# A change to a kernel

A Trainium2 kernel in raw Bass. Each change is traced through the code before it is run; then its result is given, and at the end why.

## The inputs

From the reference program:

~~~python
D_MODEL = 1024
BATCH = 1
SEQ = 512
DEPTH = 1
DEC_BATCH = 8
DEC_SEQ = 1
PAST_LEN = 4096
PAGE_SIZE = 128
D_A = D_MODEL
D_B = D_MODEL
D_C = D_MODEL
K_A = 3
K_B = 31
CHUNK = 128
C_GROUPS = 8
C_HEAD = D_C // C_GROUPS
N_BRANCH = 3
SPLIT_WIDTHS = (D_A, D_A, D_A, D_B, D_B, D_C, D_C, N_BRANCH * D_MODEL)
D_IN_TOTAL = 3 * D_A + 2 * D_B + 2 * D_C + N_BRANCH * D_MODEL
N_EXPERTS = 16
N_EXPERT_GROUPS = 4
EXPERTS_PER_GROUP = N_EXPERTS // N_EXPERT_GROUPS
TOP_K = 2
D_EXPERT = D_MODEL // 2
ALPHA = (2 * DEPTH) ** 0.25
BETA = (8 * DEPTH) ** -0.25
LN_EPS = 1e-5
kernel_name = 'parallel_conv_chunkmlp_moe_decode_step'
_drawn_inputs = setup_inputs
def setup_inputs(seed: int = 0) -> dict:
    key = jax.random.key(seed)
    ks = iter(jax.random.split(key, 40))
    f32 = jnp.float32
    def nrm(shape, scale):
        return jax.random.normal(next(ks), shape, f32) * scale
    return {
        'x_prompt': nrm((BATCH, SEQ, D_MODEL), 1.0),
        'x_sample': nrm((DEC_BATCH, DEC_SEQ, D_MODEL), 1.0),
        'state_conv_a': nrm((DEPTH, DEC_BATCH, K_A - 1, D_A), 1.0),
        'state_conv_b': nrm((DEPTH, DEC_BATCH, K_B - 1, D_B), 1.0),
        'w_in': nrm((DEPTH, D_MODEL, D_IN_TOTAL), D_MODEL ** -0.5),
        'conv_a_w': nrm((DEPTH, K_A, D_A), K_A ** -0.5),
        'w_a_out': nrm((DEPTH, D_A, D_MODEL), BETA * D_A ** -0.5),
        'conv_b_w': nrm((DEPTH, K_B, D_B), K_B ** -0.5),
        'conv_b_bias': nrm((DEPTH, D_B), 0.02),
        'norm_b_g': 1.0 + nrm((DEPTH, D_B), 0.1),
        'norm_b_b': nrm((DEPTH, D_B), 0.02),
        'w_b_out': nrm((DEPTH, D_B, D_MODEL), BETA * D_B ** -0.5),
        'v_norm_g': 1.0 + nrm((DEPTH, D_C), 0.1),
        'v_norm_b': nrm((DEPTH, D_C), 0.02),
        'w_spatial': nrm((DEPTH, C_GROUPS, CHUNK, CHUNK), CHUNK ** -0.5),
        'b_spatial': 1.0 + nrm((DEPTH, C_GROUPS, CHUNK), 0.1),
        'w_c_out': nrm((DEPTH, D_C, D_MODEL), BETA * D_C ** -0.5),
        'w_o': nrm((DEPTH, D_MODEL, D_MODEL), BETA * D_MODEL ** -0.5),
        'ln1_g': 1.0 + nrm((DEPTH, D_MODEL), 0.1),
        'ln1_b': nrm((DEPTH, D_MODEL), 0.02),
        'router_w': nrm((D_MODEL, N_EXPERTS), D_MODEL ** -0.5),
        'router_b': nrm((N_EXPERTS,), 0.01),
        'expert_w_gate': nrm((DEPTH, N_EXPERTS, D_MODEL, D_EXPERT), D_MODEL ** -0.5),
        'expert_w_up': nrm((DEPTH, N_EXPERTS, D_MODEL, D_EXPERT), D_MODEL ** -0.5),
        'expert_w_down': nrm((DEPTH, N_EXPERTS, D_EXPERT, D_MODEL), BETA * D_EXPERT ** -0.5),
        'ln2_g': 1.0 + nrm((DEPTH, D_MODEL), 0.1),
        'ln2_b': nrm((DEPTH, D_MODEL), 0.02),
    }
def setup_inputs(seed=0):
    import zlib
    import numpy as np
    out = dict(_drawn_inputs(seed))
    spreads = {}
    factors = {'norm_b_b': 8.0, 'v_norm_b': 2.778, 'ln2_b': 2.816, 'conv_b_bias': 3.829}
    for name, (base, spread) in spreads.items():
        noise = np.random.default_rng([zlib.crc32(name.encode()), seed]).standard_normal(out[name].shape)
        drawn = base * np.exp(spread * noise) if base else spread * noise
        out[name] = __import__('jax').numpy.asarray(drawn.astype(out[name].dtype))
    for name, factor in factors.items():
        out[name] = (out[name] * factor).astype(out[name].dtype)
    return out
~~~

## The kernel

This version passes the check below. Parts that the changes do not touch are left out, as marked.

~~~python
from contextlib import ExitStack
import concourse.bass as bass
from concourse import mybir
F32 = mybir.dt.float32
F32R = mybir.dt.float32r
BF16 = mybir.dt.bfloat16
I32 = mybir.dt.int32
ALU = mybir.AluOpType
ACT = mybir.ActivationFunctionType
AX = mybir.AxisListType
P = 128
D = 1024
KB = D // P
TP, TS = 512, 8
T = TP + TS
HALF = T // 2
NTB = 5
KA, KC = 3, 31
E, EF = 16, 512
FB = EF // P
# ... lines 21 to 27 stand in the diff
EPS = 1e-5
A_BG, A_CG, A_H, B_VAL, B_GATE, C_U, C_V, G_A, G_B, G_C = (D * i for i in range(10))
# ... lines 30 to 48 left out
    def __init__(self, eng, sem, start=0):
        self.eng, self.sem, self.base, self.n, self.var = eng, sem, start, 0, None
# ... lines 51 to 56 left out
    def wait(self, lag=0):
        self.eng.wait_ge(self.sem, self.value(lag))
    def enter(self, i, per):
        self.outer, self.per, self.var, self.n0 = self.n, per, i * per, self.n
# ... lines 61 to 68 left out
def build(nc, x_prompt, x_sample, state_conv_a, state_conv_b, w_in, conv_a_w, w_a_out, conv_b_w, conv_b_bias,
# ... lines 70 to 82 left out
    with ExitStack() as ctx:
# ... lines 84 to 93 left out
        def place(name, where, shape, dt=F32, plus=0):
            return nc.alloc_sbuf_tensor_at(name, shape, dt, offset=at[where] + plus)
# ... lines 96 to 101 left out
        def sem(name):
            return ctx.enter_context(nc.semaphore(name))
# ... lines 104 to 110 left out
        vt = place("vt", "Q_HI", [P, 4, D])
        sq = place("sq", "Q_LO", [P, KB, T])
        sq_h = place("sq_h", "RING", [P, KB, T])
        tails = place("tails", "Q_LO", [38, 3, D])
        raw = place("raw", "RING", [P, 2, KB, P])
        w_hi = place("w_hi", "RING", [P, 2, KB, P], F32R, plus=2 * D * 4)
        w_lo = place("w_lo", "RING", [P, 2, KB, P], F32R, plus=4 * D * 4)
        x_tok = place("x_tok", "V", [P, 4, D])
        rows = place("rows", "M", [NROWS, D])
        xs_tok = place("xs_tok", "M", [TS, D], plus=D * 4)
        sb_tok = place("sb_tok", "M", [120, 2, D], plus=2 * D * 4)
        ws_nat = place("ws_nat", "CB", [P, KB, P])
        sb_t = place("sb_t", "Q_LO", [P, KB, TS, KC - 1])
        WB = KB * EF * 4
        slot_at = ("P_HI", "X_HI", "Q_HI")
        w_e = {"gate": [place(f"w_gate{i}", r, [P, D * FB]) for i, r in enumerate(slot_at)],
               "up": [place(f"w_up{i}", r, [P, D * FB], plus=WB) for i, r in enumerate(slot_at)],
# ... lines 128 to 136 stand in the diff
        h_back = place("h_back", "Q_HI", [P, NTB, D])
        ln2_rows = place("ln2_rows", "Q_HI", [P, 2, D], plus=NTB * D * 4)
        ev = [sb(f"ev{i}", [P, T]) for i in range(5)]
        b_pad = sb("b_pad", [P, KC - 1 + T])
        a_pad = sb("a_pad", [P, KA - 1 + T])
        acc_b = sb("acc_b", [P, T])
        acc_a = sb("acc_a", [P, T])
        par = sb("par", [P, KB * NROWS])
        bs = sb("bs", [P, KB, P])
        w00 = sb("w00", [P, KB])
        ws_t = sb("ws_t", [P, KB, P])
        ident = sb("ident", [P, P])
        mean_w = sb("mean_w", [P, P])
        tail_b = sb("tail_b", [P, KB, 38])
# ... lines 151 to 154 left out
        std = sb("std", [P, T])
        sums_b = acc_b
        sums = acc_a
# ... lines 158 to 162 left out
        id_cols = sb("id_cols", [P, NTB, 2], BF16)
        probs, oh1, oh2, t1, t2, posm = (place(f"router{i}", "b_pad", [P, NTB, E], plus=i * NTB * E * 4) for i in range(6))
        e_off, c4 = sb("e_off", [P, NTB, E]), sb("c4", [P, NTB, E])
        mb = sb("mb", [P, NTB, E], BF16)
        g_m1, g_m2, g_t, g_best = (sb(f"g{i}", [P, NTB, GROUPS]) for i in range(4))
        s_max, s_sum, s_w1, s_w2, s_ps, s_t, s_slot = (sb(f"s{i}", [P, NTB]) for i in range(7))
        slot_a, slot_b = sb("slot_a", [P, NTB], I32), sb("slot_b", [P, NTB], I32)
        ids = sb("ids", [C, 2], I32)
# ... lines 171 to 183 stand in the diff
        agg = sb("agg", [P, 2, 4])
        assert cursor[0] <= nc.sbuf_usable_end - 64, (cursor[0], nc.sbuf_usable_end)
        pr = [ctx.enter_context(nc.psum_tensor(f"pr{i}", [P, 2, 512], F32)) for i in range(2)]
        work = [ctx.enter_context(nc.psum_tensor(f"work{i}", [P, 2, 512], F32)) for i in range(2)]
# ... lines 188 to 224 left out
        y_in = [sem(f"y_in{b}") for b in range(NTB)]
# ... lines 226 to 228 left out
        MATRICES = ("gate", "up", "down")
        class Pass:
            def __init__(self, tag):
                self.onehot_ready, self.ids_mm, self.ids_ready = sem(tag + "onehot"), sem(tag + "ids_mm"), sem(tag + "ids_ready")
                self.gathered = sem(tag + "gathered")
                self.turned, self.hs_hi_ready, self.hs_lo_ready = sem(tag + "turned"), sem(tag + "hs_hi"), sem(tag + "hs_lo")
                self.landed = {k: [sem(tag + f"{k}_in{i}") for i in range(3)] for k in MATRICES}
                self.hi = {k: sem(tag + f"{k}_hi") for k in MATRICES}
# ... lines 237 to 244 stand in the diff
        READ = {"rows": (setup_done, 1), "xs": (x_split, KB + 1), "sb0": (setup_done, 2), "sb1": (setup_done, 3),
                "ws0": (setup_done, 4), "ws1": (setup_done, 5), "meanV": (centred, 1), "varV": (std_ready, 1),
# ... lines 247 to 250 left out
        READ.update({f"ht{b}": (h_tok_ready, b + 1) for b in range(NTB)})
# ... lines 252 to 256 left out
            return eng.value_load(count_i[0:1, 0:1], min_val=0, max_val=T)
        def each_tile(eng, step):
# ... lines 259 to 269 stand in the diff
            sp.dma_start(xs_tok[:], x_sample[:, 0, :]).then_inc(x_in, 16)
            def load(slot, n, view, col):
                sp.wait_ge(w_split, n * 2 + 2)
                sp.sem_inc(loads_begun, 1)
                sp.dma_start(raw[:, slot], view[:, :, bass.ds(col, P)]).then_inc(raw_in[slot], 16)
# ... lines 275 to 277 left out
            def pairs(n0, gate, out_v):
                with sp.Fori(0, KB) as o:
                    load(0, o * 2 + n0, in_v, o * P + gate)
# ... lines 281 to 291 left out
            views = {"gate": (gate_v, KB), "up": (up_v, KB), "down": (down_v, FB)}
            def expert_load(ps, s, e, kind):
# ... lines 294 to 314 stand in the diff
                    n = P if b < 4 else TS
                    sp.wait_ge(h_tok_ready, b + 1)
                    sp.dma_start(h_rows[b * P:b * P + n, :], h_tok[b][:]).then_inc(h_stored, 16)
            early = [(e, kind) for e in (0, 1) for kind in MATRICES][:4]
            for i in range(KB):
                load(i % 2, N_WO + i, o_v, i * P)
                if i % 2 and i // 2 < len(early):
                    e, kind = early[i // 2]
# ... lines 323 to 326 left out
                    expert_load(first, e, e, kind)
            expert_load(first, 1, 1, "up")
            sp.wait_ge(proj_done, 2 + N_END)
            expert_load(first, 2, 2, "gate")
            expert_load(first, 2, 2, "up")
            expert_load(first, 1, 1, "down")
            h_out()
            expert_load(first, 2, 2, "down")
            sp.sem_inc(first.stored, 16)
            expert_pass(first, 0, 0)
# ... lines 337 to 342 left out
            with sp.If(n_max > C):
                store(first, E - 1, E - 1, 0)
                sp.wait_ge(first.stored, 16 * (E + 1))
                sp.sem_inc(further.stored, 16)
# ... lines 347 to 352 left out
                sp.wait_ge(further.stored, 16 * (E * (PASSES - 1) + 1))
                load_back()
            with sp.Else():
                load_back()
                store(first, E - 1, E - 1, 0)
                sp.wait_ge(first.stored, 16 * (E + 1))
                sp.nop()
            sp.sem_inc(y_read, 1)
# ... lines 361 to 370 left out
        def _(pool):
            chain = Tally(pool, pool_chain)
            pool.sem_inc(w_split, 4)
# ... lines 374 to 383 left out
            def lower(slot, n):
                for h in range(2):
                    k = slice(h * KB // 2, (h + 1) * KB // 2)
                    pool.wait_ge(w_rounded, n * 2 + (h + 1))
                    pool.tensor_tensor(w_lo[:, slot, k], raw[:, slot, k], w_hi[:, slot, k].bitcast(F32), ALU.subtract).then_inc(w_split, 1)
# ... lines 389 to 396 left out
            pool.iota(id_cols[:, :, 0], pattern=[[P, NTB]], base=0, channel_multiplier=0, allow_small_or_imprecise_dtypes=True)
            pool.iota(id_cols[:, :, 1], pattern=[[0, NTB]], base=0, channel_multiplier=1, allow_small_or_imprecise_dtypes=True)
            pool.iota(e_off[:], pattern=[[0, NTB], [C, E]], base=0, channel_multiplier=0, allow_small_or_imprecise_dtypes=True)
            pool.iota(c4[:].rearrange("p b (g i) -> p (b g) i", i=PER_GROUP), pattern=[[0, NTB * GROUPS], [-1, PER_GROUP]],
# ... lines 401 to 407 left out
            def gather(ps, m, t):
                pool.wait_ge(ps.ids_ready, t + 2)
                pool.wait_ge(ps.turned, t + 1)
# ... lines 411 to 437 stand in the diff
            def finish(table):
                pool.wait_ge(y_read, 1)
                pool.wait_ge(slots_ready, 2)
                def fetch(b):
                    n = P if b < 4 else TS
                    for dst, slot in ((y_a, slot_a), (y_b, slot_b)):
                        pool.indirect_dma_start(out=dst[0:n, b, :], out_offset=None, in_=table,
                                                in_offset=bass.IndirectOffsetOnAxis(ap=slot[0:n, b:b + 1], axis=0)).then_inc(y_in[b], 16)
                for b in range(NTB):
                    fetch(b)
                for b in range(NTB):
# ... lines 449 to 452 left out
            with pool.If(n_max > C):
                with pool.Fori(0, PASSES - 1) as q:
                    expert_pass(further, q * E)
# ... lines 456 to 459 left out
        def _(act):
            act.sem_inc(evacuated, 2)
# ... lines 462 to 467 left out
            act.dma_start(bs[:], b_spatial[0].partition_broadcast(P)).then_inc(spatial_in, 16)
# ... lines 469 to 472 left out
            def round_w(slot, use, n):
                act.wait_ge(raw_in[slot], use * 16 + 16)
                act.wait_ge(proj_done, n + 1)
                for h in range(2):
                    k = slice(h * KB // 2, (h + 1) * KB // 2)
                    act.activation(w_hi[:, slot, k], raw[:, slot, k], ACT.Copy).then_inc(w_rounded, 1)
# ... lines 479 to 481 left out
            def halves(ap):
                return ap.rearrange("p (h t) -> p h t", h=2)
            for j in range(KB):
                act.wait_ge(x_turned, j + 1)
                act.activation(x_hi[:, j, 0:TP], pr[j // 2 % 2][:, j % 2, :], ACT.Copy).then_inc(x_rounded, 1)
            act.wait_ge(round_done, DONE["xs"])
            act.activation(x_hi[:, :, TP:T], work[TILE["xs"]][:, 0, 0:KB * TS].rearrange("p (k s) -> p k s", s=TS),
                           ACT.Copy).then_inc(x_rounded, 1)
# ... lines 490 to 516 left out
            def singles(n0, m0, count, last=False):
# ... lines 518 to 523 left out
                if last:
                    for s in range(2):
# ... lines 526 to 529 left out
                        evacuate(n, pr[s], halves(ev[2 * s][:]))
            def root(name, k):
# ... lines 532 to 534 left out
                act.activation(halves(std[:]), work[TILE[name]][:, :, 0:HALF], ACT.Sqrt, bias=eps_t[:, 0:1]).then_inc(std_ready, 1)
# ... lines 536 to 540 left out
            for c in range(4):
                act.wait_ge(round_done, DONE[f"vt{c}"])
                act.activation(vt[:, c, :].rearrange("p (h t) -> p h t", h=2), work[TILE[f"vt{c}"]][:], ACT.Copy).then_inc(vt_ready, 1)
            for i, (name, k) in enumerate((("tailB", 38), ("tailA", 10), ("tailV", 8))):
                act.wait_ge(round_done, DONE[name])
                act.activation(tails[0:k, i, :].rearrange("p (h t) -> p h t", h=2), work[TILE[name]][0:k], ACT.Copy).then_inc(tails_ready, 1)
# ... lines 547 to 551 left out
            act.dma_start(new_v_sample[0, :, 0, :], tails[0:8, 2, :]).then_inc(tails_out, 16)
            singles(N_U, 8, 8)
# ... lines 554 to 571 stand in the diff
                               bias=par[:, k * NROWS + R_L1B:k * NROWS + R_L1B + 1]).then_inc(h_ready, 1)
            act.wait_ge(lg_turned, 1)
            act.activation(lg[0:E, :].rearrange("p (h t) -> p h t", h=2), work[TILE["logits"]][0:E, :, 0:HALF], ACT.Copy).then_inc(lg_ready, 1)
            act.wait_ge(logits_ready, 1)
            act.activation(probs[:], probs[:], ACT.Exp).then_inc(exp_ready, 1)
            for b in range(NTB):
                n = P if b < 4 else TS
                act.wait_ge(round_done, DONE[f"ht{b}"])
# ... lines 580 to 625 stand in the diff
                act.nop()
            with act.Else():
                act.nop()
            for b in range(NTB):
# ... lines 630 to 637 left out
        def _(pe):
            pe.sem_inc(proj_done, 2)
            pe.wait_ge(const_ready, 1)
            pe.wait_ge(x_in, 32)
            for j in range(KB):
                if j >= 4:
                    pe.wait_ge(x_split, j - 3)
                for b in range(4):
                    mm = pe.transpose(pr[j // 2 % 2][:, j % 2, b * P:(b + 1) * P], x_tok[:, b, j * P:(j + 1) * P], ident[:])
                mm.then_inc(x_turned, 1)
            pe.wait_ge(rows_in, 160)
            for k in range(KB):
                mm = pe.transpose(work[1][:, 0, k * NROWS:(k + 1) * NROWS], rows[:, k * P:(k + 1) * P], ident[0:NROWS, 0:NROWS])
            mm.then_inc(round_done, 1)
            for k in range(KB):
                mm = pe.transpose(work[0][:, 0, k * TS:(k + 1) * TS], xs_tok[:, k * P:(k + 1) * P], ident[0:TS, 0:TS])
# ... lines 654 to 746 left out
            for k in range(KB):
                pe.wait_ge(h_ready, k + 1)
                for h in range(2):
                    mm = pe.matmul(work[TILE["logits"]][0:E, h, 0:HALF], rw[:, k, :], m[:, k, h * HALF:(h + 1) * HALF],
# ... lines 751 to 753 left out
            for b in range(NTB):
                n = P if b < 4 else TS
                mm = pe.transpose(work[TILE["logits"]][0:n, 0, b * E:(b + 1) * E], lg[0:E, b * P:b * P + n], ident[0:E, 0:E])
            mm.then_inc(round_done, 1)
            for b in range(NTB):
                n = P if b < 4 else TS
                work_wait(pe, f"ht{b}")
                for k in range(KB):
                    mm = pe.transpose(work[TILE[f"ht{b}"]][0:n, k // 4, k % 4 * P:(k % 4 + 1) * P], m[:, k, b * P:b * P + n], ident[:])
# ... lines 763 to 766 left out
            for b in range(NTB):
                mm = pe.matmul(work[0][:, 0, b * E:(b + 1) * E], tri[:], mb[:, b, :], start=True, stop=(b == 0))
                for c in range(b):
                    mm = pe.matmul(work[0][:, 0, b * E:(b + 1) * E], ones_b[:], mb[:, c, :], start=False, stop=(c == b - 1))
            for b in range(NTB):
                mm = pe.matmul(work[0][:, 0, NTB * E:(NTB + 1) * E], ones_b[:], mb[:, b, :], start=(b == 0), stop=(b == NTB - 1))
            mm.then_inc(round_done, 1)
            def find_ids(ps, t):
# ... lines 775 to 839 stand in the diff
                    pe.wait_ge(further.y_ready, q * E + (E + 1))
# ... lines 841 to 845 left out
        def _(dve):
            chain = Tally(dve, dve_chain)
            last = [chain]
            def do(ins, tally=chain):
                tally.inc(ins)
                last[0] = tally
            def settle():
                last[0].wait()
            gates = Tally(dve, gated, 3)
            dve.sem_inc(gated, 3)
# ... lines 856 to 865 left out
            do(dve.memset(b_pad[:, 0:KC - 1], 0.0))
# ... lines 867 to 936 left out
            def centre(name, z):
                dve.wait_ge(round_done, DONE[name])
                for h in range(2):
                    part = z[:, :, h * HALF:(h + 1) * HALF]
# ... lines 941 to 957 left out
            def merge(n0, o, b, how):
                dve.wait_ge(evacuated, o * 2 + (n0 + 1 + 3))
                gate, prod = ev[2 * b], ev[2 * b + 1]
# ... lines 961 to 1057 left out
            def step(ins, tally=chain):
                do(ins, tally)
                settle()
# ... lines 1061 to 1079 left out
            step(dve.scalar_tensor_tensor(probs[:], oh1[:], -2.0, probs[:], ALU.mult, ALU.add))
            first_of(grp(probs), flat(g_m2), grp(oh2), flat(g_t), PER_GROUP)
            step(dve.tensor_tensor(g_t[:], g_m1[:], g_m2[:], ALU.add))
# ... lines 1083 to 1086 left out
            do(dve.tensor_tensor(mb[:, 0:4, :], oh1[:, 0:4, :], oh2[:, 0:4, :], ALU.add))
            do(dve.tensor_tensor(mb[0:TS, 4, :], oh1[0:TS, 4, :], oh2[0:TS, 4, :], ALU.add), to_mb)
            do(dve.tensor_tensor(g_m1[:], g_m1[:], g_best[:], ALU.mult))
            step(dve.tensor_tensor(g_m2[:], g_m2[:], g_best[:], ALU.mult))
            do(dve.tensor_reduce(s_w1[:], g_m1[:], AX.X, ALU.add))
            step(dve.tensor_reduce(s_w2[:], g_m2[:], AX.X, ALU.add))
            step(dve.tensor_tensor(s_sum[:], s_w1[:], s_w2[:], ALU.add))
# ... lines 1094 to 1099 left out
            do(dve.tensor_copy(pos[:], work[0][:, 0, 0:NTB * E].rearrange("p (b e) -> p b e", e=E)))
            step(dve.tensor_reduce(s_ps[:, 0:1], work[0][:, 0, NTB * E:(NTB + 1) * E], AX.X, ALU.max))
            do(dve.tensor_copy(count_i[:], s_ps[:, 0:1]), to_count)
            step(dve.tensor_tensor(posm[:], pos[:], mb[:], ALU.mult))
            step(dve.scalar_tensor_tensor(posm[:], mb[:], -1.0, posm[:], ALU.add, ALU.add))
            def mark(ps, e):
                dve.tensor_tensor(onehot[:], rep(iota, 1, NTB), posm[:, :, bass.ds(e, 1)].to_broadcast([P, NTB, C]),
                                  ALU.is_equal).then_inc(ps.onehot_ready, 1)
# ... lines 1108 to 1162 stand in the diff
                do(dve.tensor_tensor(t2[:], oh[:], e_off[:], ALU.mult))
                do(dve.tensor_tensor(probs[:], oh[:], pos[:], ALU.mult))
                settle()
                do(dve.tensor_reduce(s_slot[:], t2[:], AX.X, ALU.add))
                step(dve.tensor_reduce(s_ps[:], probs[:], AX.X, ALU.add))
                step(dve.tensor_tensor(s_slot[:], s_slot[:], s_ps[:], ALU.add))
                for k in range(1, PASSES):
                    step(dve.tensor_scalar(s_t[:], s_ps[:], float(k * C), float(E * C - C), ALU.is_ge, ALU.mult))
                    step(dve.tensor_tensor(s_slot[:], s_slot[:], s_t[:], ALU.add))
                step(dve.tensor_copy(out[:], s_slot[:]), to_slots)
# ... lines 1173 to 1179 stand in the diff
                    dve.wait_ge(more_posm, q + 1)
                    expert_pass(further, q * E)
# ... lines 1182 to 1185 left out
            def combine(b):
# ... lines 1187 to 1191 left out
                step(dve.scalar_tensor_tensor(a, a, s_w1[0:n, b:b + 1], h_back[0:n, b, :], ALU.mult, ALU.add))
                step(dve.scalar_tensor_tensor(a, y_b[0:n, b, :], s_w2[0:n, b:b + 1], a, ALU.mult, ALU.add))
# ... lines 1194 to 1200 left out
            def shift(b):
                n, s = P if b < 4 else TS, b % 2
                dve.wait_ge(fin_g, b + 1)
                do(dve.tensor_tensor(fin[0:n, b, :], fin[0:n, b, :], ln2_rows[0:n, 1, :], ALU.add), to_fin)
            last[0] = chain
# ... lines 1206 to 1230 left out
~~~

## The check

Each version is built for the chip and then run in the instruction-level simulator with its race detector on. The run must end, and the outputs must be finite and agree with the reference within bounds. A version can fail by a data race, a semaphore race, a deadlock, NaN or inf, wrong values, a read of memory that it has not written, or a refusal by the build. The simulator fills memory that was never written with NaN and refuses most reads of bytes that still belong to an earlier tile.

## Change 1, to the kernel above

~~~diff
--- before.py
+++ after.py
@@ -21,7 +21,9 @@
 GROUPS, PER_GROUP = 4, 4
 CH = 4
 CW = D * FB // CH
-BY_POOL = {"gate": (1, 3), "up": (1,), "down": (1,)}
+BY_POOL = {"gate": (1, 3), "up": (1, 3), "down": (1,)}
+RING_AT = {"gate": (0, 1, 2, 3), "up": (4, 5, 0, 1), "down": (2, 3, 4, 5), "last": (0, 1, 2, 3)}
+N_RING = 6
 C = 96
 PASSES = -(-T // C)
 ALPHA = 2.0 ** 0.25
@@ -128,9 +130,7 @@
                "down": [place(f"w_down{i}", r, [P, D * FB], plus=2 * WB) for i, r in enumerate(slot_at)]}
         w_e_lo = {kind: [place(f"w_{kind}_lo{i}", r, [P, D * FB], F32R, plus=j * WB) for i, r in enumerate(slot_at)]
                   for j, kind in enumerate(("gate", "up", "down"))}
-        ring = place("ring", "RING", [P, CH, CW], F32R)
-        hs = place("hs", "RING", [C, D], plus=4 * D * 4)
-        y_out = place("y_out", "RING", [C, D], plus=5 * D * 4)
+        ring = place("ring", "RING", [P, N_RING, CW], F32R)
         y_a = place("y_a", "X_HI", [P, NTB, D])
         y_b = place("y_b", "X_HI", [P, NTB, D], plus=NTB * D * 4)
         fin = place("fin", "Q_HI", [P, NTB, D], plus=(NTB + 2) * D * 4)
@@ -171,13 +171,14 @@
         count_i = sb("count_i", [P, 1], I32)
         h_tok = [place("h_tok0", "RING", [P, D], plus=4 * D * 4), place("h_tok1", "RING", [P, D], plus=5 * D * 4),
                  place("h_tok2", "bs", [P, D]), place("h_tok3", "ws_t", [P, D]), place("h_tok4", "ev0", [TS, D])]
-        hs_hi = place("hs_hi", "ev0", [P, 2, KB, C], F32R)
-        hs_lo = place("hs_lo", "bs", [P, 2, KB, C], F32R)
-        silu = place("silu", "ev3", [C, EF])
-        u = place("u", "acc_b", [C, EF])
+        hs_x = [place("hs_x0", "ev0", [P, KB, 2, C], F32R), place("hs_x1", "bs", [P, KB, 2, C], F32R)]
+        hs = place("hs", "tail_b", [C, D])
+        silu = place("silu", "ev3", [P, FB, C])
         u_hi = place("u_hi", "ev4", [P, FB, C], F32R, plus=C * 4)
-        u_lo = place("u_lo", "acc_a", [P, FB, C], F32R)
-        onehot = place("onehot", "std", [P, NTB, C], BF16)
+        y_out = place("y_out", "b_pad", [C, D], plus=6 * NTB * E * 4)
+        u = place("u", "b_pad", [P, FB, C], plus=6 * NTB * E * 4 + D * 4)
+        u_lo = place("u_lo", "b_pad", [P, FB, C], F32R, plus=6 * NTB * E * 4 + D * 4 + FB * C * 4)
+        onehot = place("onehot", "b_pad", [P, NTB, C], BF16, plus=6 * NTB * E * 4 + D * 4 + 2 * FB * C * 4)
         iota = ev[4][:, 0:C]
         lg = ev[3]
         stats = sb("stats", [P, 2, 2, 6])
@@ -237,8 +238,8 @@
                 self.lo_dve = {k: sem(tag + f"{k}_lo_dve") for k in MATRICES}
                 self.lo_pool = {k: sem(tag + f"{k}_lo_pool") for k in MATRICES}
                 self.done = {k: sem(tag + f"{k}_done") for k in MATRICES}
-                self.silu_ready, self.u_ready, self.y_ready = sem(tag + "silu"), sem(tag + "u"), sem(tag + "y_ready")
-                self.u_turned, self.u_hi_ready, self.u_lo_ready = sem(tag + "u_turned"), sem(tag + "u_hi"), sem(tag + "u_lo")
+                self.gate_summed, self.silu_ready, self.up_summed = sem(tag + "gate_summed"), sem(tag + "silu"), sem(tag + "up_summed")
+                self.u_ready, self.u_hi_ready, self.u_lo_ready, self.y_ready = sem(tag + "u"), sem(tag + "u_hi"), sem(tag + "u_lo"), sem(tag + "y_ready")
                 self.stored = sem(tag + "stored")
         first, further = Pass("first_"), Pass("more_")
         block = ctx.enter_context(nc.Block())
@@ -259,11 +260,28 @@
             step(0, 0, 0)
             with eng.Fori(0, 2) as i:
                 for m in range(1, 7):
-                    step(i * 6 + m, m, i * 2 + m // 3)
+                    step(i * 6 + m, m, i * 2)
             for e in (13, 14, 15):
-                step(e, e, e // 3)
+                step(e, e, 0)
         def chunk(kind, slot, i, of=w_e):
-            return of[kind][slot][:, i * CW:(i + 1) * CW]
+            whole = of[kind][slot][:]
+            if kind == "down":
+                return whole[:, i * CW:(i + 1) * CW].rearrange("p (k f) -> p k f", f=P)
+            return whole.rearrange("p (k f) -> p k f", f=EF)[:, :, i * P:(i + 1) * P]
+        def rounded(kind, i, last=False):
+            return ring[:, RING_AT["last" if last else kind][i]].rearrange("p (k f) -> p k f", f=P)
+        def halves_of(t):
+            return t[:, :, 0:4 * C].rearrange("p b (j h t) -> p b j t h", j=2, h=2)
+        def by_bank(t):
+            return t[:].rearrange("p (b j) t -> p b j t", b=2)
+        def before_chunk(ps, kind, i, t, last=False):
+            if last:
+                return (ps.done["up"], t * CH + CH) if i < 2 else (ps.done["down"], t * CH + i - 1)
+            if kind == "gate":
+                return (ps.done["up"], (t - 1) * CH + i + 3) if i < 2 else (ps.done["down"], (t - 1) * CH + i - 1)
+            if kind == "up":
+                return (ps.done["down"], (t - 1) * CH + i + 3) if i < 2 else (ps.done["gate"], t * CH + i - 1)
+            return (ps.done["gate"], (t + 1) * CH + i + 3) if i < 2 else (ps.done["up"], (t + 1) * CH + i - 1)
         @block.sync
         def _(sp):
             sp.dma_start(x_tok[:], x_prompt[0].rearrange("(b p) n -> p b n", p=P)).then_inc(x_in, 16)
@@ -294,21 +312,20 @@
                 view, k = views[kind]
                 sp.dma_start(w_e[kind][s][:].rearrange("p (k n) -> p k n", k=k), view[:, bass.ds(e * k, k), :]).then_inc(ps.landed[kind][s], 16)
             def reload(ps, s, e, kind, t):
-                sp.wait_ge(ps.done[kind], t * CH + CH)
+                sp.wait_ge(ps.done[kind], t * CH + (2 * CH if kind == "down" else CH))
                 expert_load(ps, s, e + 3, kind)
             def store(ps, e, t, row0):
                 sp.wait_ge(ps.y_ready, t + 2)
                 sp.dma_start(y_rows[bass.ds(e * C + row0, C), :], y_out[:]).then_inc(ps.stored, 16)
             def expert_pass(ps, row0, n0):
-                def step(e, m, third):
+                def step(e, m, i2):
                     if m <= 12:
                         reload(ps, m % 3, e, "gate", e + n0)
+                        reload(ps, m % 3, e, "up", e + n0)
                     if m:
                         if m <= 13:
                             reload(ps, (m - 1) % 3, e - 1, "down", e + n0 - 1)
                         store(ps, e - 1, e + n0 - 1, row0)
-                    if m <= 12:
-                        reload(ps, m % 3, e, "up", e + n0)
                 each_tile(sp, step)
             def h_out():
                 for b in range(NTB):
@@ -411,27 +428,28 @@
                 pool.sem_inc(gathers_begun, 1)
                 pool.indirect_dma_start(out=hs[:], out_offset=None, in_=h_rows,
                                         in_offset=bass.IndirectOffsetOnAxis(ap=ids[:, m % 2:m % 2 + 1], axis=0)).then_inc(ps.gathered, 16)
-            def low_parts(ps, kind, s, t):
+            def low_parts(ps, kind, s, t, last=False):
                 for i in BY_POOL[kind]:
                     pool.wait_ge(ps.hi[kind], t * CH + (i + 1))
-                    pool.tensor_tensor(chunk(kind, s, i, w_e_lo), chunk(kind, s, i), ring[:, i].bitcast(F32), ALU.subtract).then_inc(ps.lo_pool[kind], 1)
+                    pool.tensor_tensor(chunk(kind, s, i, w_e_lo), chunk(kind, s, i), rounded(kind, i, last).bitcast(F32),
+                                       ALU.subtract).then_inc(ps.lo_pool[kind], 1)
             def expert_pass(ps, n0):
                 gather(ps, 0, n0)
-                def step(e, m, third):
+                if ps is further:
+                    low_parts(ps, "gate", 0, n0)
+                def step(e, m, i2):
                     t = e + n0
-                    if m or ps is further:
-                        low_parts(ps, "gate", m % 3, t)
                     if m == 0:
                         gather(ps, 1, t + 1)
-                        low_parts(ps, "up", 0, t)
-                    else:
+                    low_parts(ps, "up", m % 3, t)
+                    if m:
                         low_parts(ps, "down", (m - 1) % 3, t - 1)
                     if m <= 13:
                         gather(ps, m, t + 2)
-                    if m:
-                        low_parts(ps, "up", m % 3, t)
+                    if m < 15:
+                        low_parts(ps, "gate", (m + 1) % 3, t + 1)
                 each_tile(pool, step)
-                low_parts(ps, "down", 0, n0 + (E - 1))
+                low_parts(ps, "down", 0, n0 + (E - 1), last=True)
             low_parts(first, "gate", 0, 0)
             pool.wait_ge(h_stored, 16 * NTB)
             expert_pass(first, 0)
@@ -554,18 +572,17 @@
             gate_pairs(N_GC, 16, 8, with_b=True)
             gate_pairs(N_GB, 24, 8)
             singles(N_WO, 32, 8, last=True)
-            def rounded_parts(ps, kind, s, use, t, before=None, chunks=range(CH)):
+            def rounded_parts(ps, kind, s, use, t, free=(), last=False):
                 act.wait_ge(ps.landed[kind][s], use * 16 + 16)
-                for i in chunks:
-                    if before:
-                        prev, tp = before
-                        act.wait_ge(ps.done[prev], tp * CH + (i + 1))
-                    act.activation(ring[:, i], chunk(kind, s, i), ACT.Copy).then_inc(ps.hi[kind], 1)
+                for i in range(CH):
+                    if i not in free:
+                        act.wait_ge(*before_chunk(ps, kind, i, t, last))
+                    act.activation(rounded(kind, i, last), chunk(kind, s, i), ACT.Copy).then_inc(ps.hi[kind], 1)
             for k in range(KB):
                 act.wait_ge(h_centred, k + 1)
                 act.activation(sq_h[:, k, :], m[:, k, :], ACT.Square).then_inc(sq_h_ready, 1)
             root("varH", 2)
-            rounded_parts(first, "gate", 0, 0, 0)
+            rounded_parts(first, "gate", 0, 0, 0, free=range(CH))
             for k in range(KB):
                 act.wait_ge(h_white, k + 1)
                 act.activation(m[:, k, :], m[:, k, :], ACT.Identity, scale=par[:, k * NROWS + R_L1G:k * NROWS + R_L1G + 1],
@@ -580,46 +597,40 @@
                 act.activation(h_tok[b][:].rearrange("p (h t) -> p h t", h=2), work[TILE[f"ht{b}"]][0:n], ACT.Copy).then_inc(h_tok_ready, 1)
             def tokens_in(ps, m, t):
                 act.wait_ge(ps.turned, t + 2)
-                act.activation(hs_hi[:, m % 2].rearrange("p (h k) t -> p h (k t)", h=2), work[0][:, :, 0:KB // 2 * C], ACT.Copy).then_inc(ps.hs_hi_ready, 1)
-            def u_in(ps, t):
-                act.wait_ge(ps.u_turned, t + 1)
-                act.activation(u_hi[:].rearrange("p f t -> p (f t)"), pr[1][:, 0, 0:FB * C], ACT.Copy).then_inc(ps.u_hi_ready, 1)
+                act.activation(hs_x[m % 2][:, :, 0, :].rearrange("p (h k) t -> p h k t", h=2),
+                               work[0][:, :, 0:KB // 2 * C].rearrange("p h (k t) -> p h k t", t=C), ACT.Copy).then_inc(ps.hs_hi_ready, 1)
+            def gate_silu(ps, t):
+                act.wait_ge(ps.gate_summed, t + 2)
+                act.activation(silu[:], silu[:], ACT.Silu).then_inc(ps.silu_ready, 1)
             def rows_out(ps, t):
-                act.wait_ge(ps.done["down"], t * CH + CH)
+                act.wait_ge(ps.done["down"], t * CH + 2 * CH)
                 act.wait_ge(ps.stored, t * 16 + 16)
                 act.activation(y_out[:].rearrange("p (h n) -> p h n", h=2), work[1][0:C], ACT.Copy).then_inc(ps.y_ready, 1)
             def expert_pass(ps, n0, uses):
-                def step(e, m, third):
-                    t, s, last_s = e + n0, m % 3, (m - 1) % 3
-                    third_before = third - 1 if m % 3 == 0 else third
-                    if m or ps is further:
-                        rounded_parts(ps, "gate", s, third + uses[s], t, before=("up", t - 1) if m else None)
+                if ps is further:
+                    act.wait_ge(ps.done["down"], n0 * CH + CH)
+                    rounded_parts(ps, "gate", 0, uses[0], n0, free=range(CH))
+                def step(e, m, i2):
+                    t, s, last_s, next_s = e + n0, m % 3, (m - 1) % 3, (m + 1) % 3
                     if m == 0:
                         tokens_in(ps, 0, t)
-                        rounded_parts(ps, "up", s, uses[s], t, before=("gate", t))
-                    else:
-                        use = third_before + uses[last_s]
-                        rounded_parts(ps, "down", last_s, use, t - 1, before=("gate", t), chunks=range(CH - 1))
-                        u_in(ps, t - 1)
-                        rounded_parts(ps, "down", last_s, use, t - 1, before=("gate", t), chunks=(CH - 1,))
+                    rounded_parts(ps, "up", s, i2 + m // 3 + uses[s], t, free=() if m else (0, 1))
                     if m < 15:
                         tokens_in(ps, m + 1, t + 1)
-                    act.wait_ge(ps.done["gate"], t * CH + CH)
-                    act.wait_ge(ps.u_ready, t + 1)
-                    act.activation(silu[:], pr[0][0:C, 0, :], ACT.Silu).then_inc(ps.silu_ready, 1)
+                    gate_silu(ps, t)
                     if m:
-                        rounded_parts(ps, "up", s, third + uses[s], t, before=("down", t - 1))
+                        rounded_parts(ps, "down", last_s, i2 + (m - 1) // 3 + uses[last_s], t - 1)
+                    if m < 15:
+                        rounded_parts(ps, "gate", next_s, i2 + (m + 1) // 3 + uses[next_s], t + 1)
+                    if m:
                         rows_out(ps, t - 1)
                 each_tile(act, step)
-                rounded_parts(ps, "down", 0, uses[0] + 5, n0 + (E - 1), before=("up", n0 + (E - 1)))
-                u_in(ps, n0 + (E - 1))
+                rounded_parts(ps, "down", 0, uses[0] + 5, n0 + (E - 1), last=True)
                 rows_out(ps, n0 + (E - 1))
-            act.sem_inc(first.silu_ready, 1)
             act.sem_inc(first.y_ready, 1)
             expert_pass(first, 0, (0, 0, 0))
             n_max = further_passes(act)
             with act.If(n_max > C):
-                act.sem_inc(further.silu_ready, 1)
                 act.sem_inc(further.y_ready, 1)
                 with act.Fori(0, PASSES - 1) as q:
                     expert_pass(further, q * E, (q * 6, q * 5, q * 5))
@@ -775,65 +786,72 @@
                 pe.wait_ge(ps.onehot_ready, t + 1)
                 pe.wait_ge(ps.ids_ready, t + 1)
                 for b in range(NTB):
-                    mm = pe.matmul(pr[1][0:C, 1, 0:2], onehot[:, b, :], id_cols[:, b, :], start=(b == 0), stop=(b == NTB - 1))
+                    mm = pe.matmul(pr[0][0:C, 1, 448:450], onehot[:, b, :], id_cols[:, b, :], start=(b == 0), stop=(b == NTB - 1))
                 mm.then_inc(ps.ids_mm, 1)
             def turn(ps, t):
                 pe.wait_ge(ps.gathered, t * 16 + 16)
                 for k in range(KB):
                     mm = pe.transpose(work[0][:, k // 4, k % 4 * C:(k % 4 + 1) * C], hs[:, k * P:(k + 1) * P], ident[0:C, 0:C])
                 mm.then_inc(ps.turned, 1)
-            def product(ps, kind, s, t, hi, lo, out, halves):
-                k_of = CW // (halves * 512)
+            def low_wait(ps, kind, i, t):
+                by_pool = i in BY_POOL[kind]
+                mine = BY_POOL[kind] if by_pool else [j for j in range(CH) if j not in BY_POOL[kind]]
+                pe.wait_ge((ps.lo_pool if by_pool else ps.lo_dve)[kind], t * len(mine) + (list(mine).index(i) + 1))
+            def into(ps, kind, s, t, x, out):
                 for i in range(CH):
-                    by_pool = i in BY_POOL[kind]
-                    mine = BY_POOL[kind] if by_pool else [j for j in range(CH) if j not in BY_POOL[kind]]
-                    pe.wait_ge((ps.lo_pool if by_pool else ps.lo_dve)[kind], t * len(mine) + (list(mine).index(i) + 1))
-                    w_lo_i, w_hi_i = chunk(kind, s, i, w_e_lo), ring[:, i]
-                    for kk in range(k_of):
-                        k = i * k_of + kk
-                        for h in range(halves):
-                            cols = slice(kk * 512 * halves + h * 512, kk * 512 * halves + (h + 1) * 512)
-                            for x, w in ((hi, w_hi_i), (hi, w_lo_i), (lo, w_hi_i)):
-                                mm = pe.matmul(out(h), x[:, k, :], w[:, cols], start=(k == 0 and x is hi and w is w_hi_i),
-                                               stop=(k == k_of * CH - 1 and x is lo))
+                    low_wait(ps, kind, i, t)
+                    hi_w, lo_w = rounded(kind, i), chunk(kind, s, i, w_e_lo)
+                    cols = i % 2 * 2 * C
+                    both, first_half = out[:, i // 2, cols:cols + 2 * C], out[:, i // 2, cols:cols + C]
+                    for k in range(KB):
+                        if k < KB - 1:
+                            pe.matmul(both, hi_w[:, k, :], x[:, k].rearrange("p h t -> p (h t)"), start=(k == 0), stop=False)
+                            pe.matmul(first_half, lo_w[:, k, :], x[:, k, 0, :], start=False, stop=False)
+                        else:
+                            pe.matmul(first_half, lo_w[:, k, :], x[:, k, 0, :], start=False, stop=False)
+                            mm = pe.matmul(both, hi_w[:, k, :], x[:, k].rearrange("p h t -> p (h t)"), start=False, stop=True)
                     mm.then_inc(ps.done[kind], 1)
-            def down(ps, s, t):
+            def down(ps, s, t, last=False):
                 pe.wait_ge(ps.u_lo_ready, t + 1)
                 pe.wait_ge(ps.y_ready, t + 1)
-                product(ps, "down", s, t, u_hi, u_lo, lambda h: work[1][0:C, h, :], 2)
-            def turn_u(ps, t):
-                pe.wait_ge(ps.u_ready, t + 2)
-                for f in range(FB):
-                    mm = pe.transpose(pr[1][:, 0, f * C:(f + 1) * C], u[:, f * P:(f + 1) * P], ident[0:C, 0:C])
-                mm.then_inc(ps.u_turned, 1)
+                for i in range(CH):
+                    low_wait(ps, "down", i, t)
+                    hi_w, lo_w = (v.rearrange("p k f -> p (k f)") for v in (rounded("down", i, last), chunk("down", s, i, w_e_lo)))
+                    for h in range(2):
+                        cols = slice(h * 512, (h + 1) * 512)
+                        for x, w in ((u_hi, hi_w), (u_hi, lo_w), (u_lo, hi_w)):
+                            mm = pe.matmul(work[1][0:C, h, :], x[:, i, :], w[:, cols], start=(i == 0 and x is u_hi and w is hi_w),
+                                           stop=(i == CH - 1 and x is u_lo))
+                    mm.then_inc(ps.done["down"], 1)
             def expert_pass(ps, n0):
                 find_ids(ps, n0)
                 find_ids(ps, n0 + 1)
                 turn(ps, n0)
-                def step(e, m, third):
+                def step(e, m, i2):
                     t, s = e + n0, m % 3
-                    x_hi_t, x_lo_t = hs_hi[:, m % 2], hs_lo[:, m % 2]
                     pe.wait_ge(ps.hs_lo_ready, t + 1)
-                    pe.wait_ge(ps.silu_ready, t + 1)
-                    product(ps, "gate", s, t, x_hi_t, x_lo_t, lambda h: pr[0][0:C, 0, :], 1)
+                    pe.wait_ge(ps.gate_summed, t + 1)
+                    pe.wait_ge(ps.ids_ready, t + (3 if m < 15 else 2))
+                    into(ps, "gate", s, t, hs_x[m % 2], pr[0])
+                    if m < 15:
+                        turn(ps, t + 1)
+                    pe.wait_ge(ps.up_summed, t + 1)
+                    into(ps, "up", s, t, hs_x[m % 2], pr[1])
+                    pe.wait_ge(ps.gate_summed, t + 2)
                     if m <= 13:
                         find_ids(ps, t + 2)
                     if m:
-                        turn_u(ps, t - 1)
-                    if m < 15:
-                        turn(ps, t + 1)
-                    if m:
                         down(ps, (m - 1) % 3, t - 1)
-                    product(ps, "up", s, t, x_hi_t, x_lo_t, lambda h: pr[0][0:C, 1, :], 1)
                 each_tile(pe, step)
-                turn_u(ps, n0 + (E - 1))
-                down(ps, 0, n0 + (E - 1))
+                down(ps, 0, n0 + (E - 1), last=True)
             pe.sem_inc(first.turned, 1)
+            pe.sem_inc(first.done["down"], CH)
             pe.wait_ge(h_tok_ready, NTB)
             expert_pass(first, 0)
             n_max = further_passes(pe)
             with pe.If(n_max > C):
                 pe.sem_inc(further.turned, 1)
+                pe.sem_inc(further.done["down"], CH)
                 pe.wait_ge(first.y_ready, E + 1)
                 with pe.Fori(0, PASSES - 1) as q:
                     expert_pass(further, q * E)
@@ -1108,55 +1126,64 @@
             def take_ids(ps, m, t):
                 dve.wait_ge(ps.ids_mm, t + 1)
                 with nc.allow_low_precision(reason="whole numbers"):
-                    dve.tensor_reduce(ids[:, m % 2:m % 2 + 1], pr[1][0:C, 1, 0:2], AX.X, ALU.add).then_inc(ps.ids_ready, 1)
-            def low_parts(ps, kind, s, t, chunks=range(CH)):
+                    dve.tensor_reduce(ids[:, m % 2:m % 2 + 1], pr[0][0:C, 1, 448:450], AX.X, ALU.add).then_inc(ps.ids_ready, 1)
+            def low_parts(ps, kind, s, t, last=False, chunks=range(CH)):
                 for i in chunks:
                     if i not in BY_POOL[kind]:
                         dve.wait_ge(ps.hi[kind], t * CH + (i + 1))
-                        dve.tensor_tensor(chunk(kind, s, i, w_e_lo), chunk(kind, s, i), ring[:, i].bitcast(F32), ALU.subtract).then_inc(ps.lo_dve[kind], 1)
+                        dve.tensor_tensor(chunk(kind, s, i, w_e_lo), chunk(kind, s, i), rounded(kind, i, last).bitcast(F32),
+                                          ALU.subtract).then_inc(ps.lo_dve[kind], 1)
             def tokens_low(ps, m, t):
                 dve.wait_ge(ps.hs_hi_ready, t + 1)
-                part = lambda x: x[:, m % 2].rearrange("p (h k) t -> p h (k t)", h=2)
-                dve.tensor_tensor(part(hs_lo), work[0][:, :, 0:KB // 2 * C], part(hs_hi).bitcast(F32), ALU.subtract).then_inc(ps.hs_lo_ready, 1)
+                part = lambda h: hs_x[m % 2][:, :, h, :].rearrange("p (h k) t -> p h k t", h=2)
+                dve.tensor_tensor(part(1), work[0][:, :, 0:KB // 2 * C].rearrange("p h (k t) -> p h k t", t=C), part(0).bitcast(F32),
+                                  ALU.subtract).then_inc(ps.hs_lo_ready, 1)
+            def gate_sum(ps, t):
+                dve.wait_ge(ps.done["gate"], t * CH + CH)
+                dve.tensor_reduce(by_bank(silu), halves_of(pr[0]), AX.X, ALU.add).then_inc(ps.gate_summed, 1)
             def gated_product(ps, t):
-                dve.wait_ge(ps.silu_ready, t + 2)
                 dve.wait_ge(ps.done["up"], t * CH + CH)
-                dve.tensor_tensor(u[:], silu[:], pr[0][0:C, 1, :], ALU.mult).then_inc(ps.u_ready, 1)
-            def u_low(ps, t):
+                dve.tensor_reduce(by_bank(u), halves_of(pr[1]), AX.X, ALU.add).then_inc(ps.up_summed, 1)
+                dve.wait_ge(ps.silu_ready, t + 1)
+                dve.wait_ge(ps.up_summed, t + 2)
+                dve.tensor_tensor(u[:], u[:], silu[:], ALU.mult).then_inc(ps.u_ready, 1)
+            def u_parts(ps, t):
+                dve.wait_ge(ps.u_ready, t + 1)
+                dve.wait_ge(ps.done["down"], t * CH + CH)
+                dve.tensor_copy(u_hi[:], u[:]).then_inc(ps.u_hi_ready, 1)
                 dve.wait_ge(ps.u_hi_ready, t + 1)
-                dve.tensor_tensor(u_lo[:].rearrange("p f t -> p (f t)"), pr[1][:, 0, 0:FB * C],
-                                  u_hi[:].rearrange("p f t -> p (f t)").bitcast(F32), ALU.subtract).then_inc(ps.u_lo_ready, 1)
+                dve.tensor_tensor(u_lo[:], u[:], u_hi[:].bitcast(F32), ALU.subtract).then_inc(ps.u_lo_ready, 1)
             def expert_pass(ps, n0):
                 mark(ps, 0)
                 take_ids(ps, 0, n0)
                 mark(ps, 1)
                 take_ids(ps, 1, n0 + 1)
-                def step(e, m, third):
+                low_parts(ps, "gate", 0, n0)
+                def step(e, m, i2):
                     t = e + n0
-                    low_parts(ps, "gate", m % 3, t)
-                    if m:
-                        gated_product(ps, t - 1)
+                    if m == 0:
+                        tokens_low(ps, 0, t)
                     if m <= 13:
                         mark(ps, e + 2)
+                    low_parts(ps, "up", m % 3, t)
+                    gate_sum(ps, t)
                     if m:
-                        low_parts(ps, "down", (m - 1) % 3, t - 1, range(CH - 1))
-                        u_low(ps, t - 1)
-                        low_parts(ps, "down", (m - 1) % 3, t - 1, (CH - 1,))
-                    else:
-                        tokens_low(ps, 0, t)
-                        low_parts(ps, "up", 0, t)
+                        low_parts(ps, "down", (m - 1) % 3, t - 1, chunks=(0,))
+                    if m < 15:
+                        tokens_low(ps, m + 1, t + 1)
+                    if m:
+                        low_parts(ps, "down", (m - 1) % 3, t - 1, chunks=range(1, CH))
+                    gated_product(ps, t)
                     if m <= 13:
                         take_ids(ps, m, t + 2)
                     if m < 15:
-                        tokens_low(ps, m + 1, t + 1)
-                    if m:
-                        low_parts(ps, "up", m % 3, t)
+                        low_parts(ps, "gate", (m + 1) % 3, t + 1)
+                    u_parts(ps, t)
                 each_tile(dve, step)
-                gated_product(ps, n0 + (E - 1))
-                low_parts(ps, "down", 0, n0 + (E - 1))
-                u_low(ps, n0 + (E - 1))
+                low_parts(ps, "down", 0, n0 + (E - 1), last=True)
             dve.sem_inc(first.ids_ready, 1)
-            dve.sem_inc(first.u_ready, 1)
+            dve.sem_inc(first.gate_summed, 1)
+            dve.sem_inc(first.up_summed, 1)
             dve.wait_ge(const_ready, 4)
             expert_pass(first, 0)
             for oh, out in ((oh1, slot_a), (oh2, slot_b)):
@@ -1173,7 +1200,8 @@
             n_max = further_passes(dve)
             with dve.If(n_max > C):
                 dve.sem_inc(further.ids_ready, 1)
-                dve.sem_inc(further.u_ready, 1)
+                dve.sem_inc(further.gate_summed, 1)
+                dve.sem_inc(further.up_summed, 1)
                 dve.wait_ge(first.y_ready, E + 1)
                 with dve.Fori(0, PASSES - 1) as q:
                     dve.tensor_scalar(posm[:], posm[:], -float(C), None, ALU.add).then_inc(more_posm, 1)
~~~

### Trace

1. Hunks in order.
   - Constants: `BY_POOL["up"]` becomes (1, 3); `RING_AT` and `N_RING = 6` are new.
   - Placement: `ring` [P,6,CW]; `hs` moves to `tail_b`; `hs_x0/1` replace `hs_hi/hs_lo`; `silu` and `u` become [P,FB,C]; `y_out`, `u`, `u_lo`, `onehot` start 1920 bytes into `b_pad`.
   - Semaphores: `gate_summed` and `up_summed` added, `u_turned` removed.
   - Helpers: `each_tile` passes `i*2`; `chunk`, `rounded`, `before_chunk`.
   - SP: reload order and the `down` count.
   - Pool, ACT, PE, DVE: new order; gate and up are computed transposed into `pr[0]` and `pr[1]`; ids move to `pr[0]` bank 1, columns 448:450; `done["down"]` starts at 4.

2. Chunk shapes. CW = 1024. A gate/up chunk is [P,8,128] with row step 512; a down chunk is one 1024-wide row viewed as 8 by 128. `rounded` is [P,8,128]. `w_e_lo` shares addresses with `w_e`, so the subtraction is in place with identical patterns. Each low part waits for `hi`, which follows ACT's read. This closes.

3. Loop indices. For e = 7 (i = 1, m = 1): use 2+0 = 2 = 7//3. For e = 12: 2+2 = 4. The next gate, e+1 = 13: 2+7//3 = 4 = 13//3. The tail uses i2 = 0 with full m. Slots by m%3 and m%2 agree because 6 divides by both.

4. Does every ring write follow its last reader? ACT's order is up(t), down(t-1), gate(t+1).
   - up(t) chunk 0 takes slot 4, last held by down(t-2) chunk 2: finished count 4+4(t-2)+3 = 4(t-1)+3, the helper's value. Chunk 2 takes slot 0 from gate(t) chunk 0: 4t+1, equal.
   - down(t-1) chunk 0 takes slot 2 from gate(t) chunk 2: 4t+3, equal. Chunk 2 takes slot 4 from up(t) chunk 0: 4t+1, equal.
   - gate(t+1) chunk 0 takes slot 0 from up(t) chunk 2: 4t+3. Chunk 2 takes slot 2 from down(t-1) chunk 0: 4+4(t-1)+1 = 4t+1. Equal.
   - Last down(15): slots 0 and 1 wait for up count 64; slots 2 and 3 wait for 61 and 62, the two down(14) chunks.

5. The first trip has no down. gate(1) chunk 2 asks down count 1, already met by the initial 4, while slot 2 holds gate(0). `gate_silu(ps, 0)` earlier on ACT waits `gate_summed` 2, set after gate count 4. up(1) chunk 0 asks 3, also already met, with slot 4 holding up(0); gate(1) chunk 1 already waited for up count 4. Both hold. In a further pass ACT first waits for `n0*CH+CH`, meaning every earlier down of the further passes.

6. Slots 4 and 5 lie on `h_tok0` and `h_tok1`. up(0) chunks 0 and 1 wait for nothing in the ring. They follow `tokens_in(ps, 0, t)`, needing `turned` 2, hence `gathered`, hence Pool's `h_stored` 80. The token stores have landed.

7. Space. `b_pad` 2200, `a_pad` 2088, `acc_b` and `acc_a` 2080 each: 8448 bytes. `y_out` covers 1920 to 6016, `u` to 7552, `u_lo` to 9088, `onehot` to 10048. The tail enters `par`, 32*NROWS bytes, followed by `bs`, where `hs_x1` lives. NROWS is not printed; clearing `bs` needs about 50 rows. The printed inputs with D columns give 3+31+7 = 41, and the 16 rows of `state_conv_a` would give 57, matching ten DMAs in `rows_in` 160; then, with each region rounded up to 32 bytes, `par` ends at 10304. This is inferred. `par` is read for LN1 before `h_ready`, before routing and `mark`. The routers end at 1920.

8. `hs` needs 4096 bytes from `tail_b` (1216). Lines 151 to 154 and then `std` (2080) follow. The deciding lines are left out: whether something live stands there or just after `std` cannot be settled. The visible residents are dead by the gather. `hs_x0` needs 6144 of the 6240 bytes of ev0 to ev2; `u_hi` ends at 1920 of 2080 in ev4.

9. PSUM flags. In `into`, two chunks share a bank, columns 0:192 and 192:384. Chunk 1's start clears the bank's bits after chunk 0 is complete. Inside a chunk, `both` starts and `first_half` adds where bits are set. The Trainium skill's PSUM page says a start clears bits, not data, so finished sums stay. The ids start in `pr[0]` bank 1 comes after `gate_summed` t+2, so DVE has read the sums. The next gate waits `ids_ready` t+3: at m = 0 it is n0+3; at m = 14, 17; at m = 15 the need is also 17. These counts match.

10. Arithmetic. The moving block holds high and low tokens. The first half receives w_hi*x_hi + w_lo*x_hi, the second w_hi*x_lo; reducing over h adds them. Feature block f = i = 2b+j matches `by_bank`. The reduction reads P by (2,2,96,2), four free dims; the Trainium skill's SBUF page describes a 4-D operand layout. The down product uses `x[:, i, :]` against row block i, correct for [P,FB,C]. VectorE reads one PSUM operand at a time.

11. Operand reuse on DVE. `gated_product` waits `up_summed` t+2 after its own reduction (initial 1). `u_parts` waits `u_ready` t+1 and `u_hi_ready` t+1. u_hi/u_lo overwrite only after down count 4t+4, which is down(t-1). Does the reduction into `u` at t overtake `u_parts(t-1)` reading `u`? It waits for up(t), and PE needed `lo_dve` up(t), a later DVE instruction than that read on a strict FIFO. `silu` is rewritten after `u_ready` was waited for.

12. Tokens. `tokens_in(t+1)` waits `turned` t+3, set after PE finished up(t-1), the last reader of that half. `turn(t+1)` follows `hs_lo_ready` t+1, so both readers of `work[0]` are finished, and DVE's read waits for ACT's.

13. Deadlock walk, middle t. PE gate(t), turn(t+1), up(t), ids(t+2), down(t-1). ACT's down chunk 2 needs up(t) chunk 0, which PE reaches with `up_summed` t+1 from the previous trip. DVE's token low part comes before down chunks 1 to 3. ACT's gate(t+1) chunk 2 needs down(t-1) chunk 0, whose low part and `u_lo_ready` t exist. Pool's gather(t+2) needs `turned` t+3 and `take_ids`, neither depending on Pool's later work. At t = 0, `u_parts` needs 4, preset. At the end `rows_out(15)` waits 68 = 4+64. No cycle appears.

14. SP: gate and up reload at 4t+4, down at 4(t-1)+8 = 4+4t; stores follow `y_ready`. Loads for further passes are in left-out lines. `load_back` follows the store of expert 14, so Q_HI is free.

15. Forecast: no certain fault was found. The riskiest printed access is ACT's write to ring slots 2 and 4 on the second tile, where the preset count lets the wait through; `gate_silu` and gate(1) chunk 1's wait close it. The remaining doubt is the stretch of `hs` past `tail_b` and of `onehot` near `bs`. A pass is expected.

Verdict before the run: it passes the check (chance of passing: 79 in 100).

### Result

The version passed the check. It also gave the right result on a Trainium2 chip.

## Why change 1 passed

A near version failed with a data race:

~~~text
PsumBankConflict: PSUM bank conflict (core 0): PE WRITE(pr1) and the earlier DVE READ(pr1) both use PSUM bank 3, partitions 0-31, and nothing orders them: the earlier instruction is DVE instruction #619 and engine PE is only synchronized with DVE instructions through #618.
Prior Instruction I-10455 : DVE TensorReduce wait:S[first_ids_mm]>=3 out=[dt.int32@ids_145_set:[[2, 96], [1, 1]]] in=[dt.float32@pr1_set+960:[[1024, 96], [1, 2]]] op=AluOpType.add axis=AxisListType.X  update:S[first_ids_ready]++1
[cut]
~~~

From that version to this one (the hunks that bear on the fault; one other is left out):

~~~diff
--- before.py
+++ after.py
@@ -787,5 +787,5 @@
                 pe.wait_ge(ps.ids_ready, t + 1)
                 for b in range(NTB):
-                    mm = pe.matmul(pr[1][0:C, 1, 448:450], onehot[:, b, :], id_cols[:, b, :], start=(b == 0), stop=(b == NTB - 1))
+                    mm = pe.matmul(pr[0][0:C, 1, 448:450], onehot[:, b, :], id_cols[:, b, :], start=(b == 0), stop=(b == NTB - 1))
                 mm.then_inc(ps.ids_mm, 1)
             def turn(ps, t):
@@ -832,11 +832,13 @@
                     pe.wait_ge(ps.hs_lo_ready, t + 1)
                     pe.wait_ge(ps.gate_summed, t + 1)
+                    pe.wait_ge(ps.ids_ready, t + (3 if m < 15 else 2))
                     into(ps, "gate", s, t, hs_x[m % 2], pr[0])
-                    if m <= 13:
-                        find_ids(ps, t + 2)
                     if m < 15:
                         turn(ps, t + 1)
                     pe.wait_ge(ps.up_summed, t + 1)
                     into(ps, "up", s, t, hs_x[m % 2], pr[1])
+                    pe.wait_ge(ps.gate_summed, t + 2)
+                    if m <= 13:
+                        find_ids(ps, t + 2)
                     if m:
                         down(ps, (m - 1) % 3, t - 1)
@@ -1125,5 +1127,5 @@
                 dve.wait_ge(ps.ids_mm, t + 1)
                 with nc.allow_low_precision(reason="whole numbers"):
-                    dve.tensor_reduce(ids[:, m % 2:m % 2 + 1], pr[1][0:C, 1, 448:450], AX.X, ALU.add).then_inc(ps.ids_ready, 1)
+                    dve.tensor_reduce(ids[:, m % 2:m % 2 + 1], pr[0][0:C, 1, 448:450], AX.X, ALU.add).then_inc(ps.ids_ready, 1)
             def low_parts(ps, kind, s, t, last=False, chunks=range(CH)):
                 for i in chunks:
@@ -1165,6 +1167,4 @@
                         mark(ps, e + 2)
                     low_parts(ps, "up", m % 3, t)
-                    if m <= 13:
-                        take_ids(ps, m, t + 2)
                     gate_sum(ps, t)
                     if m:
@@ -1175,4 +1175,6 @@
                         low_parts(ps, "down", (m - 1) % 3, t - 1, chunks=range(1, CH))
                     gated_product(ps, t)
+                    if m <= 13:
+                        take_ids(ps, m, t + 2)
                     if m < 15:
                         low_parts(ps, "gate", (m + 1) % 3, t + 1)
~~~

The easiest place to break is the PSUM bank shared by the id sums and a weight product. The near version kept the ids in `pr[1][0:C, 1, 448:450]`, element offset 512 + 448 = 960, as the message prints. DVE ran `take_ids(ps, m, t + 2)` right after its "up" low parts. The wait `first_ids_mm>=3` identifies the read for tile 2, in trip 0. PE then wrote `pr1`, likely the up product's chunk 2, the first to use its second bank. PE waited for `lo_dve`, which orders only work before the read (#618), and for `up_summed` at 1, its preset. Nothing covered #619. Separate columns do not help: by the PSUM page, the conflict goes by bank and 32-partition quadrant.

Here the ids use the second bank of `pr[0]`. `pe.wait_ge(ps.ids_ready, t + (3 if m < 15 else 2))` precedes the gate product. After the preset and two prologue reads the count is 3, as trip 0 needs. Trip t's read makes it t + 4, exactly what gate t + 1 needs. At m = 14 and 15 both need 17, the final count of a first pass.

The reverse pair is closed by `pe.wait_ge(ps.gate_summed, t + 2)` before `find_ids(ps, t + 2)`, so `gate_sum` has read the bank.

The trace in hindsight. The forecast was right. Step 9 decided it: it checked both directions on the second bank of `pr[0]`, and its counts 3, 17 and 17 recount. Step 15 nevertheless named ring slots 2 and 4 as the riskiest access; the near version's run points to the id bank. Step 7 rested on a guess of 57 for the unprinted `NROWS`, and step 8 left open what follows `tail_b`, since those lines are left out. The passing run shows no detected fault from either overlap, though it does not confirm the guessed layout.

To carry over. When a small result is put in a PSUM bank and 32-partition quadrant that a larger product also uses, check both directions: each TensorE write into that bank and quadrant, whatever its columns, must wait for the last VectorE read there, with a count incremented by that read or by a later instruction that guarantees its completion.
